# A change to a kernel

A Trainium2 kernel in raw Bass. Each change is traced through the code before it is run; then its result is given, and at the end why.

## The inputs

From the reference program:

~~~python
D_MODEL = 1024
BATCH = 1
SEQ = 512
DEPTH = 2
GRID_W = 64
CTX_LEN = 256
N_MIXERS = 3
DN_ALPHA = (2 * DEPTH) ** 0.25
DN_BETA = (8 * DEPTH) ** -0.25
LN_EPS = 1e-5
RK_HEAD = 64
RK_HEADS = D_MODEL // RK_HEAD
RK_DECAY_LORA = 64
RK_ICLR_LORA = 64
RK_GATE_LORA = 128
RK_DECAY_SCALE = math.exp(-0.5)
RK_GN_EPS = 64e-5
POOL_WINDOWS = (2, 4, 8, 16)
POOL_GROUP = D_MODEL // len(POOL_WINDOWS)
GDN_HEAD = 128
GDN_HEADS = D_MODEL // GDN_HEAD
GDN_CONV = 4
GDN_CHUNK = 64
GDN_NORM_EPS = 1e-6
GDN_IN = 4 * D_MODEL + 4 * GDN_HEADS
D_FF = 2816
N_EXPERTS = 8
TOP_K = 2
D_FF_EXPERT = 1408
N_RWKV_LAYERS = len(range(0, DEPTH, N_MIXERS))
N_POOL_LAYERS = len(range(1, DEPTH, N_MIXERS))
N_GDN_LAYERS = len(range(2, DEPTH, N_MIXERS))
N_DENSE_LAYERS = len(range(0, DEPTH, 2))
N_MOE_LAYERS = len(range(1, DEPTH, 2))
DEPTH_2 = 1
HEAD_DIM = 64
MIX_WIDTH = D_MODEL
WIDTH_A = MIX_WIDTH // 2
WIDTH_B = MIX_WIDTH - WIDTH_A
N_HEADS_A = WIDTH_A // HEAD_DIM
CONV_WIDTH = 3
def setup_inputs(seed=0):
    out = dict(first_inputs(seed))
    for name, value in second_inputs(seed + 1).items():
        if name != "x":
            out[name + "_2"] = value
    return out
def setup_inputs(seed=0):
    import zlib
    import numpy as np
    out = dict(_drawn_inputs(seed))
    spreads = {}
    factors = {'ctx': 5.675,
     'c_ctx': 5.844,
     'rk_w1': 3.408,
     'rk_w2': 3.507,
     'rk_k_k': 6.218,
     'rk_lnx_g': 3.09,
     'rk_lnx_b': 8.0,
     'moe_router_b': 5.662,
     'norm1_g_2': 3.198,
     'q_norm_a_2': 8.0,
     'k_norm_a_2': 8.0,
     'q_norm_b_2': 8.0,
     'k_norm_b_2': 8.0,
     'lambda_q1_2': 3.799,
     'lambda_k1_2': 3.555,
     'lambda_q2_2': 4.277,
     'lambda_k2_2': 3.64,
     'conv_b_2': 5.056}
    for name, (base, spread) in spreads.items():
        noise = np.random.default_rng([zlib.crc32(name.encode()), seed]).standard_normal(out[name].shape)
        drawn = base * np.exp(spread * noise) if base else spread * noise
        out[name] = jnp.asarray(drawn.astype(out[name].dtype))
    for name, factor in factors.items():
        out[name] = (out[name] * factor).astype(out[name].dtype)
    return out
~~~

## The kernel

This version passes the check below. Parts that the changes do not touch are left out, as marked.

~~~python
from contextlib import ExitStack
import numpy as np
from concourse import mybir
from concourse.bass import AP, IndirectOffsetOnAxis, ds
F32 = mybir.dt.float32
I32 = mybir.dt.int32
F32R = mybir.dt.float32r
ALU = mybir.AluOpType
ACT = mybir.ActivationFunctionType
AX = mybir.AxisListType.X
P = 128
D = 1024
KT = D // P
SEQ = 512
CTX = 256
TOK = CTX + SEQ
HALF = TOK // 2
BANK = 512
# ... lines 19 to 26 left out
GW = SEQ + (TT - 1) * P
# ... lines 28 to 57 left out
KEPT = CONST["mS"][0]
class Marks:
    def __init__(self, sem, names, first=0):
        self.sem, self.names, self.next, self.first = sem, list(names), 0, first
        assert len(set(self.names)) == len(self.names)
    def at(self, name, it=0):
        return it * len(self.names) + self.names.index(name) + (1 + self.first)
# ... lines 65 to 68 left out
    def did(self, name):
        assert self.names[self.next % len(self.names)] == name, (name, self.names[self.next % len(self.names)])
        self.next += 1
        return self.sem, 1
# ... lines 73 to 97 left out
        self.nc, self.ring, self.width = nc, ring, width
# ... lines 99 to 109 left out
        ring = self.ring
# ... lines 111 to 132 left out
    EARLY, HALF = 9, FT // 2
    def __init__(self, kernel, ctx, name, up=FT):
        self.nc, self.ring, self.name, self.UP = kernel.nc, kernel.ring, name, up
        self.hi, self.lo = ([ctx.enter_context(self.nc.sbuf_tensor(f"sb_{q}_{name}{i}", [P, 2 * KT * P], F32R)) for i in range(2)]
                            for q in ("hi", "lo"))
        self.w_hi, self.w_lo, self.half, self.x_hi, self.x_lo = (
            kernel.sem(f"{name}_{q}") for q in ("weights_leading", "weights_rest", "half_used", "hidden_leading", "hidden_rest"))
# ... lines 140 to 146 left out
        n, at, width = self.where(item)
        before = item - 2
# ... lines 149 to 157 left out
        n, at, width = self.where(item)
# ... lines 159 to 161 left out
    def up(self, pe, ps, n, hi, lo, entered=None):
        ring, s, w_hi, w_lo = self.ring, n % SLOTS, self.hi[n % 2], self.lo[n % 2]
# ... lines 164 to 175 left out
        ring, n = self.ring, self.UP + c
# ... lines 177 to 199 left out
    def __init__(self, kernel, ctx, name, src, own, gamma, beta, layer, scale, shift, SQ, R, H, HH=None, HL=None):
        self.k, self.nc, self.src, self.own, self.SQ, self.R, self.H, self.HH, self.HL = kernel, kernel.nc, src, own, SQ, R, H, HH, HL
# ... lines 202 to 206 left out
        self.pe_m = kernel.marks(name + "_pe", ["mean"] * center + ["var", "wide"])
# ... lines 208 to 210 left out
        self.dve_m = kernel.marks(name + "_dve", (["s01", "s23", "s03"] + [f"c{k}" for k in range(KT)] if center else
                                                  ["q7", "q6", "s67", "q5", "s57"]) + ["by"] + ["scaled"] * center + ["plus", "rec"]
                                  + [x for k in range(KT + 2) for x in [f"n{k}"] * (k < KT) + [f"h{k - 2}"] * (k >= 2 and k % 2 == 0)]
                                   * (HH is not None))
# ... lines 215 to 219 left out
        ps, src, SQ, mean = self.k.ps, self.src, self.SQ, self.k.con("mean")
# ... lines 221 to 241 left out
        S, dve_m, act_m = self.nc.scalar, self.dve_m, self.act_m
# ... lines 243 to 251 left out
    def scalar(self, act, weights, ahead=None):
        S, dve_m, act_m = self.nc.scalar, self.dve_m, self.act_m
# ... lines 254 to 268 left out
        V, SQ, R, src, own, dve_m, act_m, ps = (self.nc.vector, self.SQ, self.R, self.src, self.own, self.dve_m, self.act_m, self.k.ps)
# ... lines 270 to 298 left out
        V, src, own, dve_m, act_m = self.nc.vector, self.src, self.own, self.dve_m, self.act_m
# ... lines 300 to 316 left out
        self.k, self.nc, self.src, self.gamma, self.beta, self.SQ, self.R = kernel, kernel.nc, src, gamma, beta, SQ, R
        self.layer, self.scale, self.shift = layer, scale, shift
        tiles = range(KT)
        self.pe_m, self.act_m, self.dve_m, self.pool_m = (Marks(sem, names, at) for sem, names, at in zip(kernel.norm_sems, (
            ["mean", "var", "wide"], [f"q{k}" for k in tiles] + ["root"] + [f"x{k}" for k in tiles],
            ["s01", "s23", "s03"] + [f"c{k}" for k in tiles] + ["rec"] + [f"n{k}" for k in tiles] + [f"h{k}" for k in tiles],
            ["s45"]), kernel.normed))
# ... lines 324 to 328 left out
        ps, src, SQ, mean = self.k.ps, self.src, self.SQ, self.k.con("mean")
        for x, part in enumerate((src[:, 6, :], src[:, 7, :], SQ[:, 2, :], SQ[:, 0, :])):
# ... lines 331 to 346 left out
        S, src, dve_m, act_m = self.nc.scalar, self.src, self.dve_m, self.act_m
# ... lines 348 to 358 left out
        V, src, SQ, R, ps, dve_m, act_m = self.nc.vector, self.src, self.SQ, self.R, self.k.ps, self.dve_m, self.act_m
# ... lines 360 to 372 left out
        mod = self.k.mod
# ... lines 374 to 394 left out
def project(pe, ring, ps, n, m_tiles, k_tiles, moving, width=BANK, between=None):
# ... lines 396 to 405 left out
class Kernel:
    def __init__(self, nc, A):
        self.nc, self.A = nc, A
        self.ctx = ExitStack()
        self.held = []
    def sb(self, ctx, name, *shape):
        return ctx.enter_context(self.nc.sbuf_tensor("sb_" + name, [P, *shape], F32))
    def right(self, ctx, name):
        return ctx.enter_context(self.nc.sbuf_tensor("sb_" + name, [P, KT, SEQ], F32, side="right"))
    def before(self, name, *shape):
        with self.nc.sbuf_tensor(f"sb_{name}", [P, *shape], F32) as early:
            pass
        return early
    def shared(self, ctx, name, *shape):
        with self.nc.sbuf_tensor(f"sb_{name}", [P, *shape], F32) as whole:
            pass
        return whole, ctx.enter_context(self.nc.sbuf_tensor(f"sb_{name}_rest", [P, *shape], F32R))
    def marks(self, name, names, first=0):
        return Marks(self.sem(name), names, first)
    def sem(self, name):
        sem = self.nc.alloc_semaphore(name=name)
        self.held.append(sem)
        return sem
# ... lines 429 to 432 left out
    def col(self, name, i=0, n=1):
        a = COLS[name][0] + i
        return self.par[:, a:a + n]
    def con(self, name, i=0, n=P):
        a = CONST[name][0] + i
        return self.cst[:, a:a + n] if a < KEPT else self.masks[:, a - KEPT:a - KEPT + n]
    def keep_warm(self, pe, bank, products, width=BANK):
        for _ in range(products):
            pe.matmul(self.ps[:, bank, 0:width], self.con("ones"), self.cst[:, 0:width], start=True, stop=True)
# ... lines 442 to 461 left out
            self.cst = self.sb(ctx, "consts", KEPT)
            self.mod = self.sb(ctx, "mod", 3, 48, 2)
            self.tiny = self.sb(ctx, "tiny", 8)
            self.cs = self.sb(ctx, "c_silu", 3, KT, 2)
            self.ps = ctx.enter_context(nc.psum_tensor("ps", [P, 8, BANK], F32))
# ... lines 467 to 486 left out
    def rwkv(self):
        YG = xr = self.B0
        with ExitStack() as mix:
            TW, TA, TG = self.sb(mix, "tw", TOK), self.sb(mix, "ta", TOK), self.sb(mix, "tg", SEQ)
            KV1 = self.sb(mix, "kv1", 2, TOK)
# ... lines 492 to 505 stand in the diff
        R = SEQ // GRID_W
        s_par, s_cst, s_silu, s_turn, s_mod = (
            self.sem(q) for q in ("params_in", "consts_in", "silu_c", "ada_turned", "mod_first"))
# ... lines 509 to 526 stand in the diff
            XKH = st.enter_context(nc.sbuf_tensor("sb_xk_hi", [P, KT, TOK], F32R))
            XH, XL, whole = (XKH, XVH), (XKL, XVL), (xk, xv)
            lw = [b[:, :, :].rearrange("p a n -> p (a n)")[:, 0:KT * P] for b in (KV0, KV1, row)]
            GW = row[:, 2:4, :].rearrange("p a n -> p (a n)")
            WIDE = xx[:, 0, 0:KT * 32].rearrange("p (k n) -> p k n", n=32)
# ... lines 532 to 538 stand in the diff
            def grid(t, k):
                return t[:, k, CTX:TOK].rearrange("p (r c) -> p r c", c=GRID_W)
            with nc.Block() as block:
                @block.sync
                def _(sp):
                    sp.dma_start(self.par[:, :], A["params"]).then_inc(s_par, 16)
                    for c in range(NADA):
                        if c == 6:
# ... lines 547 to 565 stand in the diff
                        sp.dma_start(ring.all[:, i * CHUNK:(i + 1) * CHUNK], A["w_r"][i]).then_inc(s_wr[i], 16)
                @block.tensor
                def _(pe):
                    pe.wait_ge(s_silu, 2)
                    for c in range(NADA):
                        pe.wait_ge(s_in[c], 16)
                        for kt in range(4):
                            both = WIDE[:, 4 * (c % 2) + kt, :]
                            w = first[c][:, kt * BANK:(kt + 1) * BANK].rearrange("p (a g n) -> p a g n", g=4, n=32)
                            for g in range(4):
# ... lines 576 to 596 stand in the diff
                            last = kv_tile(c, m, k)
                        return last
                    def first_two(m, done):
                        for k in range(KT):
                            pe.wait_ge(s_xl[m], k + 1)
                            for c in range(2):
                                last = kv_tile(c, m, k)
# ... lines 604 to 618 stand in the diff
                    first_two(0, s_kd)
                    pe.wait_ge(act_m.sem, act_m.at("g"))
                    first_two(1, s_vd)
                    for c in range(2, KT):
                        pe.wait_ge(s_wl, c + 1)
                        pe.wait_ge(s_k, c - 1)
                        kv(c, 0).then_inc(s_kd, 1)
                        pe.wait_ge(s_v, c - 1)
# ... lines 627 to 632 stand in the diff
                                out = ps[:, 4 * (c % 2) + i, HALF:HALF + P].rearrange("p (a n) -> p a n", n=32)
                                for g in range(4):
                                    last = pe.matmul(out[32 * g:32 * g + 32], self.con("ones", 0, 32), acc[:, :, g, :], start=True, stop=True)
                        last.then_inc(s_vd, 1)
                @block.scalar
                def _(act):
                    act.wait_ge(s_par, 16)
                    for v in range(2):
                        S.activation(WIDE.rearrange("p k (a v) -> p k a v", v=2)[:, :, :, v],
                                     self.col(("c", "cc")[v], 0, KT).unsqueeze(2).broadcast_to([P, KT, 16]), ACT.Silu).then_inc(s_silu, 1)
                    for v in range(2):
                        S.activation(self.cs[:, :, :, v], self.col(("c", "cc")[v], 0, 24).rearrange("p (a k) -> p a k", a=3),
                                     ACT.Silu).then_inc(s_silu, 1)
                    act.wait_ge(s_mod, 4)
                    act.wait_ge(s_x, 32)
                    for k in range(4, KT):
                        for who, a, b in ((1, 0, CTX), (0, CTX, TOK)):
# ... lines 650 to 664 stand in the diff
                    def keys(c):
                        b = c % 2
                        act.wait_ge(s_kd, c + 1)
                        if c >= 2:
                            act.wait_ge(s_kst[b], (c // 2) * 16)
# ... lines 670 to 676 stand in the diff
                            o, src = dst[:, :], ps[:, 6, :]
                        S.activation(o, src, f).then_inc(*act_m.did(name))
                    weights(0)
                    weights(1)
                    lora(0, "w", TW, ACT.Tanh)
                    features(0)
# ... lines 683 to 688 stand in the diff
                        b = c % 2
                        if c >= 2:
                            keys(c)
# ... lines 692 to 699 stand in the diff
                    for q in (*ring.used, *ring.drained):
                        pool.sem_inc(q, 1)
                    pool.wait_ge(s_hd, 4)
                    pool.wait_ge(s_ha, 4)
                    for f, c in ((slice(0, 4), 0), (slice(4, 8), CTX - 1)):
                        G.tensor_scalar(xx[:, f, c:c + 1], h[:, f, c:c + 1], -1.0, None, ALU.mult).then_inc(s_shp, 1)
                    for k, c in ((0, 0), (1, 0), (2, GRID_W - 1), (3, GRID_W - 1)):
                        last = G.tensor_scalar(grid(xx, k)[:, :, c:c + 1], grid(h, k)[:, :, c:c + 1], -1.0, None, ALU.mult)
                    last.then_inc(s_shp, 1)
                    for f, at in ((slice(4, 6), CTX), (slice(6, 8), TOK - GRID_W)):
                        G.tensor_scalar(xx[:, f, at:at + GRID_W], h[:, f, at:at + GRID_W], -1.0, None, ALU.mult).then_inc(s_shp, 1)
                    for k in range(4, KT):
# ... lines 712 to 727 stand in the diff
                        V.memset(self.tiny[:, i:i + 1], eps)
                    dve.wait_ge(s_par, 16)
                    for b in range(4):
                        dve.wait_ge(s_sum, 2 * b + 2)
                        V.transpose(row[:, b, 0:P], ps[:, b, 0:P]).then_inc(s_turn, 1)
                        dve.wait_ge(s_turn, b + 1)
# ... lines 734 to 749 left out
                    dve.wait_ge(s_ha, 4)
                    V.tensor_tensor(xx[:, 4:8, 0:CTX - 1], h[:, 4:8, 1:CTX], h[:, 4:8, 0:CTX - 1], ALU.subtract).then_inc(s_shd, 1)
                    def mix(mu, dst, k, a):
                        return V.scalar_tensor_tensor(out=dst[:, k, :], in0=xx[:, k, a:TOK], scalar=self.col("mu", mu * 8 + k),
                                                      in1=h[:, k, a:TOK], op0=ALU.mult, op1=ALU.add)
                    dve.wait_ge(s_shd, 6)
                    def rest_of(m, k):
                        dve.wait_ge(s_xh[m], k + 1)
# ... lines 758 to 775 stand in the diff
                    rest_of(0, KT - 1)
# ... lines 777 to 787 stand in the diff
                        if c >= 2:
                            dve.wait_ge(s_kst[b], (c // 2) * 16)
                        if c in SUM_AT:
                            at = 16 + 4 * SUM_AT[c]
                            for i in range(4):
                                V.transpose(ACC[i][:, 0:P], ps[:, 4 * b + i, HALF:HALF + P]).then_inc(s_turn, 1)
                            dve.wait_ge(s_turn, 4 + SUM_AT[c] + 4)
                            V.tensor_tensor(mod[:, 0, at:at + 16, 0].rearrange("p (i a) -> p i a", a=4),
                                            row[:, :, 0:P].rearrange("p i (a n) -> p i a n", n=32)[:, :, :, 0],
# ... lines 797 to 815 stand in the diff
                                    dve.wait_ge(s_acc, KT * cb + kt)
                                    V.scalar_tensor_tensor(out=ACC[cb % 4], in0=w, scalar=scale, in1=ACC[cb % 4], op0=ALU.mult,
                                                           op1=ALU.add).then_inc(s_acc, 1)
                    dve.wait_ge(s_mod, 6)
                    V.tensor_scalar(mod[:, 0, 32:40, 0], mod[:, 0, 32:40, 0], 1.0, None, ALU.add)
    def pairs(self, TW, TA, TG, YG, xr, s_wr, s_kst):
        nc, A, ring, ps = self.nc, self.A, self.ring, self.ps
        V, S, G = nc.vector, nc.scalar, nc.gpsimd
# ... lines 824 to 882 left out
        spare = [("receptance", 0, divmod(j, 4)) for j in range(turn, 4 * 6)] + values + [
# ... lines 884 to 1201 left out
                        def at(d):
                            return slice(chunk_at(n, d), chunk_at(n, d) + CH)
# ... lines 1204 to 1209 left out
                                pe.wait_ge(f_pool.sem, f_pool.at("R", p))
# ... lines 1211 to 1325 left out
                                act.wait_ge(f_pool.sem, f_pool.at("A", p - 1))
# ... lines 1327 to 1436 left out
                                    dve.wait_ge(f_pool.sem, f_pool.at("R", p - 1))
# ... lines 1438 to 1506 left out
        ring = self.ring
# ... lines 1508 to 1510 left out
    def residual(self, name, src, n, m_tiles, k_tiles, moving, layer, gate, alpha, load_x=None, parts=False):
# ... lines 1512 to 1524 left out
    def residual_block(self, name, src, n, m_tiles, k_tiles, moving, layer, gate, alpha, load_x, split):
        nc, ring, ps, X = self.nc, self.ring, self.ps, self.X
        T = X if alpha is None else self.T
        V = nc.vector
# ... lines 1529 to 1590 left out
    def norm(self, name, src, gamma, beta, layer, scale, shift):
        with ExitStack() as st:
            SQ, R = self.sb(st, name + "sq", KT, SEQ), self.sb(st, name + "r", SEQ)
# ... lines 1594 to 1607 left out
    def rwkv_out(self):
        self.residual("wo", self.A["w_o"], 4, 2, KT, lambda k: self.B0[:, k, :], 0, 16, ALPHA, load_x=self.A["xT"], parts=True)
    def ffn(self):
        nc, A, ring, ps, H, X, mod = self.nc, self.A, self.ring, self.ps, self.H, self.X, self.mod
        S, V = nc.scalar, nc.vector
        silu_m = [self.sem(f"ffn_silu{s}") for s in range(SLOTS)]
        s_zero = self.sem("rows_zeroed")
# ... lines 1615 to 1620 stand in the diff
            HID, REST = self.shared(st, "hid", FT, SEQ)
            G, ACC = self.sb(st, "silu", SLOTS, SEQ), self.sb(st, "ada_acc", 2, BANK)
            AW = [H[:, 4 * i:4 * i + 4, :].rearrange("p k n -> p (k n)") for i in range(2)]
            def ada_load(sp, j):
                for half in range(2):
                    if j:
                        sp.wait_ge(s_ada, KT * (j - 1) + 4 * half + 4)
                    sp.dma_start(AW[half], A["w_ada"][NB + 2 * j + half]).then_inc(s_aw[half], 16)
            def ada_scale(dve, j):
                if j >= 2:
                    dve.wait_ge(s_asum, j - 1)
                for kt in range(KT):
# ... lines 1633 to 1635 left out
                    if kt == 0:
                        V.tensor_scalar(ACC[:, j % 2, :], w, scale, None, ALU.mult).then_inc(s_ada, 1)
                    else:
                        dve.wait_ge(s_ada, KT * j + kt)
                        V.scalar_tensor_tensor(out=ACC[:, j % 2, :], in0=w, scalar=scale, in1=ACC[:, j % 2, :], op0=ALU.mult,
                                               op1=ALU.add).then_inc(s_ada, 1)
            def ada_sum(pe, j):
# ... lines 1643 to 1656 stand in the diff
            HH, HL = FEAT[:, 0:KT, :], FEAT[:, KT:2 * KT, :]
            NORM = self.before("ffn_squares", KT + 1, SEQ)
            EARLY = st.enter_context(nc.sbuf_tensor("sb_ffn_early", [P, flow.EARLY, SEQ], F32R))
            enter = Entry(self, st, "ln00", self.T, self.T, self.col("lng", 0, 8), self.col("lnb", 0, 8), 0, 32, 24,
                          NORM[:, 0:KT, :], NORM[:, KT, :], H, HH, HL)
# ... lines 1662 to 1762 left out
    def pool(self):
        nc, ring, ps, X, T = self.nc, self.ring, self.ps, self.X, self.T
        V, S = nc.vector, nc.scalar
        R, WIDE = SEQ // GRID_W, GRID_W + 2 * PADW
# ... lines 1767 to 1770 left out
        dve_m = self.marks("pool_dve", [f"n{k}" for k in order] + [x for g in groups for x in
                                                                  [f"s{g}.{i}" for i in range(g + 1)] + [f"mean{g}", f"pooled{g}"]] + ["gps"])
# ... lines 1773 to 1868 left out
    def experts(self):
        nc, A, ring, ps, H = self.nc, self.A, self.ring, self.ps, self.H
# ... lines 1871 to 1879 left out
        V, S = nc.vector, nc.scalar
# ... lines 1881 to 1888 left out
        rounded, parts = ([self.sem(f"moe_w_{q}{s}") for s in range(SLOTS)] for q in ("rounded", "parts"))
# ... lines 1890 to 1893 left out
        pe_m = trip_marks("moe_pe", [f"up{c}" for c in range(5)] + ["t0", "up5", "up6", "t1", "up7", "t2", "x0", "x1"]
                          + [f"down{j}" for j in range(DOWN)])
        act_m = trip_marks("moe_act", [f"silu{c}" for c in range(5)] + ["t0", "silu5", "silu6", "t1", "silu7", "t2", "x0", "x1"]
                           + [f"y{j}" for j in range(DOWN)])
        dve_m = trip_marks("moe_dve", [f"hid{c}" for c in range(5)] + ["t0", "hid5", "hid6", "t1", "hid7", "t2", "x0", "x1"])
# ... lines 1899 to 1901 left out
        with ExitStack() as st:
# ... lines 1903 to 1905 left out
            G, HR = self.sb(st, "esilu", 2, HCOL), self.sb(st, "hid_rows", FE)
# ... lines 1907 to 2291 left out
    def collect(self):
        nc, A, ps, T, X = self.nc, self.A, self.ps, self.T, self.X
        V, S = nc.vector, nc.scalar
        YA, YB = self.B0, self.H
        s_in = [self.sem(f"moe_back{t}") for t in range(TT)]
        s_t, s_pe, s_left = self.sem("moe_T"), self.sem("moe_turned"), self.sem("first_bank_read")
        dve_m = self.marks("collect_dve", [f"{q}{t}" for t in range(TT) for q in ("a", "b")])
# ... lines 2299 to 2337 left out
    def attention(self):
        nc, A, ring, ps, X, T, H, mod = self.nc, self.A, self.ring, self.ps, self.X, self.T, self.H, self.mod
        V, S = nc.vector, nc.scalar
        with ExitStack() as st:
            NORM = self.before("qkv_squares", KT + 1, SEQ)
# ... lines 2343 to 2353 left out
    def qkv(self, QK, VV, lam, NORM, s_g):
        nc, A, ring, ps, H = self.nc, self.A, self.ring, self.ps, self.H
        V, S = nc.vector, nc.scalar
        NV = 4
        s_vo, s_sq, s_sum, s_root, s_rec = (self.sem(f"qkv_{q}") for q in ("vout", "sq", "sums", "root", "rec"))
# ... lines 2359 to 2364 left out
        with nc.sbuf_tensor("sb_qkv_hh", [P, KT, SEQ], F32R, side="right") as HH:
            with nc.sbuf_tensor("sb_qkv_hl", [P, KT, SEQ], F32R, side="right") as HL:
                pass
        self.T, self.B0 = self.right(self.t, "t_more"), self.right(self.b, "b0_more")
        with ExitStack() as st:
# ... lines 2370 to 2377 stand in the diff
                    for c in range(ALL):
# ... lines 2379 to 2396 left out
                def _(pe):
# ... lines 2398 to 2401 left out
                    def values(c, tiles):
                        half = c % 2
                        for q in tiles:
                            for k in range(4):
                                kt, at = 4 * half + k, k * BANK
# ... lines 2407 to 2524 left out
    def heads(self, QK, VV, lam, O, s_g):
        nc, ps = self.nc, self.ps
        V, S, G = nc.vector, nc.scalar, nc.gpsimd
# ... lines 2528 to 2530 left out
        OUT, OUTB, WIDE = 6, 7, 5
# ... lines 2532 to 2554 left out
                                   (dve_names, "scale", tile_at(n, WIDE_A)), (dve_names, "oa", tile_at(n, OUT_A)),
# ... lines 2556 to 2768 left out
    def convffn(self):
        nc, A, ring, ps, X, H, mod = self.nc, self.A, self.ring, self.ps, self.X, self.H, self.mod
# ... lines 2771 to 2776 left out
        with ExitStack() as st:
            HID, REST = self.shared(st, "chid", FT, SEQ)
            UP = self.sb(st, "up", SLOTS, 2, SEQ + 2)
# ... lines 2780 to 2790 stand in the diff
                    return EARLY[:, k, :]
                k -= flow.EARLY
                return HH[:, k, :] if k < KT else HL[:, k - KT, :]
# ... lines 2794 to 3019 left out
~~~

## The check

Each version is built for the chip and then run in the instruction-level simulator with its race detector on. The run must end, and the outputs must be finite and agree with the reference within bounds. A version can fail by a data race, a semaphore race, a deadlock, NaN or inf, wrong values, a read of memory that it has not written, or a refusal by the build. The simulator fills memory that was never written with NaN and refuses most reads of bytes that still belong to an earlier tile. The race detector takes semaphore waits and drains, with what follows from them, as order. Queue order serves between TensorE's matmuls and transposes, except in the row-tile case below; on another engine it does not order a compute instruction's write after an earlier compute instruction's read, whatever the distance. It also counts as data races, when nothing orders them, two engines on one PSUM bank and 32-partition quadrant, reads included; two matmuls from different row tiles of one tiling mode into one bank and quadrant; and two Pool instructions in which different Q7 cores both read or both write the same 16 partitions, the cores being counted from each operand's start partition. A wait on an engine's compute instruction covers its earlier compute instructions. Most reads of SBUF or PSUM bytes last written under another tensor's name are refused, padding included.

## Change 1, to the kernel above

~~~diff
--- before.py
+++ after.py
@@ -492,14 +492,15 @@
             s_kst = [self.sem(f"kv_stored{i}") for i in range(2)]
             s_wr = [self.sem(f"w_r_in{i}") for i in range(KT // 2)]
             with ExitStack() as parts:
-                XKL, XVL, XVH = (parts.enter_context(self.nc.sbuf_tensor(f"sb_{n}", [P, KT, TOK], F32R)) for n in ("xk_lo", "xv_lo", "xv_hi"))
+                XKL, XVL, XVH, SPARE = (parts.enter_context(self.nc.sbuf_tensor(f"sb_{n}", [P, KT, TOK], F32R))
+                                        for n in ("xk_lo", "xv_lo", "xv_hi", "kv_spare"))
             with ExitStack() as xs:
                 xk, xv = self.sb(xs, "xk", KT, TOK), self.sb(xs, "xv", KT, TOK)
                 h, xx = self.sb(xs, "h", KT, TOK), self.sb(xs, "xx", KT, TOK)
-                self.opening(h, xx, xk, xv, xr, TW, TA, TG, s_wr, KV1, s_kst, XKL, XVL, XVH)
+                self.opening(h, xx, xk, xv, xr, TW, TA, TG, s_wr, KV1, s_kst, XKL, XVL, XVH, SPARE)
             self.pairs(TW, TA, TG, YG, xr, s_wr, s_kst)
         self.give_back()
-    def opening(self, h, xx, xk, xv, xr, TW, TA, TG, s_wr, KV1, s_kst, XKL, XVL, XVH):
+    def opening(self, h, xx, xk, xv, xr, TW, TA, TG, s_wr, KV1, s_kst, XKL, XVL, XVH, SPARE):
         nc, A, ring, ps, mod = self.nc, self.A, self.ring, self.ps, self.mod
         S, V, G = nc.scalar, nc.vector, nc.gpsimd
         NR, NADA = KT // 2, 8
@@ -509,18 +510,21 @@
         s_in = [self.sem(f"open_w_in{i}") for i in range(NADA)]
         s_x, s_lw, s_hd, s_ha = self.sem("x_in"), self.sem("lora_in"), self.sem("h_dve"), self.sem("h_act")
         s_shd, s_shp = self.sem("shift_dve"), self.sem("shift_pool")
-        dve_m = self.marks("mix_dve", [f"{q}{k}" for q in ("xw", "xa", "xk", "xv") for k in range(KT)] + ["xr"])
-        pe_m = self.marks("mix_pe", [f"{q}{k}" for q in ("w", "a") for k in range(KT)] + ["g"])
+        dve_m = self.marks("mix_dve", [f"{q}{k}" for q in ("xa",) for k in range(KT)] + ["xg"]
+                           + [f"{q}{k}" for q in ("xk", "xv") for k in range(KT)] + ["xr"])
+        pe_m = self.marks("mix_pe", ["w"] + [f"a{k}" for k in range(KT)] + ["g"])
         act_m = self.marks("mix_act", ["w", "a", "g"])
         s_sum, s_k, s_v = self.sem("ada_summed"), self.sem("k_copied"), self.sem("v_copied")
-        s_kd, s_vd, s_lg, s_gw = (self.sem(q) for q in ("k_summed", "v_summed", "lora_gate_in", "lora_gate_scaled"))
+        s_kd, s_vd, s_lg, s_gw = (self.sem(q) for q in ("k_summed", "v_summed", "lora_gate_in", "lora_scaled"))
         s_wh, s_wl = self.sem("kv_weights_leading"), self.sem("kv_weights_rest")
         s_xh, s_xl = [self.sem(f"{q}_leading") for q in ("xk", "xv")], [self.sem(f"{q}_rest") for q in ("xk", "xv")]
         s_aw, s_acc = [self.sem(f"ada_rest_in{i}") for i in range(3)], self.sem("ada_rest_steps")
         CHUNK = 2 * KT * P
+        spare = SPARE[:, :, :].rearrange("p k n -> p (k n)")
         raw = [ring.all[:, 2 * b * CHUNK:(2 * b + 1) * CHUNK] for b in range(2)]
-        w_lo = [ring.parts[:, 2 * b * CHUNK:(2 * b + 1) * CHUNK] for b in range(2)]
-        w_hi = [ring.parts[:, (2 * b + 1) * CHUNK:(2 * b + 2) * CHUNK] for b in range(2)]
+        raw.append(xx[:, :, :].rearrange("p k n -> p (k n)")[:, CHUNK:2 * CHUNK])
+        w_lo = [ring.parts[:, 2 * b * CHUNK:(2 * b + 1) * CHUNK] for b in range(2)] + [spare[:, CHUNK:2 * CHUNK]]
+        w_hi = [ring.parts[:, (2 * b + 1) * CHUNK:(2 * b + 2) * CHUNK] for b in range(2)] + [spare[:, 2 * CHUNK:3 * CHUNK]]
         with ExitStack() as st:
             KV0, row = self.sb(st, "kv0", 2, TOK), self.sb(st, "ada_row", 4, BANK)
             KV = (KV0, KV1)
@@ -532,7 +536,8 @@
             first = [ring.buf[s][:, 0:2048] for s in range(3)]
             first += [xk[:, :, :].rearrange("p k n -> p (k n)")[:, i * 2048:(i + 1) * 2048] for i in range(3)]
             first += [xv[:, :, :].rearrange("p k n -> p (k n)")[:, i * 2048:(i + 1) * 2048] for i in range(2)]
-            AW = [xx[:, :, :].rearrange("p k n -> p (k n)")[:, i * 2048:(i + 1) * 2048] for i in range(3)]
+            AW = [xx[:, :, :].rearrange("p k n -> p (k n)")[:, i * 1024:(i + 1) * 1024] for i in range(2)]
+            AW.append(self.sb(st, "ada_third", 1024)[:, :])
             ACC = [row[:, i, :] for i in range(4)]
             SUM_AT = {3: 0, 6: 4}
             SCALE_AT = {0: (0, 1), 1: (2, 3), 3: (4, 5), 4: (6, 7)}
@@ -547,19 +552,22 @@
                             sp.dma_start(h[:, :, 0:CTX], A["ctxT"]).then_inc(s_x, 16)
                             sp.dma_start(h[:, :, CTX:TOK], A["xT"]).then_inc(s_x, 16)
                         sp.dma_start(first[c], A["w_ada"][c]).then_inc(s_in[c], 16)
-                    sp.dma_start(self.cst[:, :], A["consts"][:, 0:KEPT]).then_inc(s_cst, 16)
                     for i in range(2):
                         sp.dma_start(lw[i], A["w_lora1"][i]).then_inc(s_lw, 16)
-                    for c in range(KT):
-                        if c < 2:
-                            sp.wait_ge(s_sum, (1, 3)[c])
+                    for c in range(2):
+                        sp.wait_ge(s_sum, (1, 3)[c])
+                        sp.dma_start(raw[c], A["w_kv"][c]).then_inc(s_in[c], 16)
+                    sp.wait_ge(s_mod, 4)
+                    sp.dma_start(lw[2], A["w_lora1"][2]).then_inc(s_lg, 16)
+                    sp.dma_start(self.cst[:, :], A["consts"][:, 0:KEPT]).then_inc(s_cst, 16)
+                    for c in range(2, KT):
+                        if c == 2:
+                            sp.wait_ge(pe_m.sem, pe_m.at("w"))
+                            sp.wait_ge(dve_m.sem, dve_m.at("xr"))
                         else:
-                            sp.wait_ge(s_kd, c - 1)
-                            sp.wait_ge(s_vd, c - 1)
-                        sp.dma_start(raw[c % 2], A["w_kv"][c]).then_inc(s_in[c], 16)
-                        if c == 1:
-                            sp.wait_ge(s_mod, 4)
-                            sp.dma_start(lw[2], A["w_lora1"][2]).then_inc(s_lg, 16)
+                            sp.wait_ge(s_kd, c - 2)
+                            sp.wait_ge(s_vd, c - 2)
+                        sp.dma_start(raw[c % 3], A["w_kv"][c]).then_inc(s_in[c], 16)
                     for i in range(NR):
                         sp.wait_ge(s_kd, KT - 1 + i // 2)
                         sp.wait_ge(s_vd, KT - 1 + i // 2)
@@ -576,21 +584,19 @@
                                 last = pe.matmul(ps[32 * g:32 * g + 32, c // 2, 0:P].rearrange("p (a n) -> p a n", n=32), both, w[:, :, g, :],
                                                  start=(c % 2 == 0 and kt == 0), stop=(c % 2 == 1 and kt == 3))
                         last.then_inc(s_sum, 1)
-                    pe.wait_ge(s_cst, 16)
-                    self.keep_warm(pe, 7, 8)
                     def lora(i, k, src, spans):
                         for b, (c, d) in enumerate(spans):
-                            last = pe.matmul(ps[:, 2 * i + b, 0:d - c], lw[i][:, k * P:(k + 1) * P], src[:, k, c:d],
+                            last = pe.matmul(ps[:, 2 * i + b if i < 2 else 6, 0:d - c], lw[i][:, k * P:(k + 1) * P], src[:, k, c:d],
                                              start=(k == 0), stop=(k == KT - 1))
                         return last
                     def kv_tile(c, m, k):
-                        b = c % 2
+                        b, at = c % 2, c % 3
                         w = slice((2 * k + m) * P, (2 * k + m + 1) * P)
                         for hf in range(2):
                             out, span = ps[:, 4 * b + 2 * m + hf, 0:HALF], slice(hf * HALF, (hf + 1) * HALF)
-                            pe.matmul(out, w_hi[b][:, w], XL[m][:, k, span], start=(k == 0), stop=False)
-                            pe.matmul(out, w_lo[b][:, w], XH[m][:, k, span], start=False, stop=False)
-                            last = pe.matmul(out, w_hi[b][:, w], XH[m][:, k, span], start=False, stop=(k == KT - 1))
+                            pe.matmul(out, w_hi[at][:, w], XL[m][:, k, span], start=(k == 0), stop=False)
+                            pe.matmul(out, w_lo[at][:, w], XH[m][:, k, span], start=False, stop=False)
+                            last = pe.matmul(out, w_hi[at][:, w], XH[m][:, k, span], start=False, stop=(k == KT - 1))
                         return last
                     def kv(c, m):
                         for k in range(KT):
@@ -604,15 +610,28 @@
                                 if k == KT - 1:
                                     last.then_inc(done, 1)
                     pe.wait_ge(s_lw, 32)
-                    for i, (q, need, src) in enumerate((("w", "xw", xk), ("a", "xa", xv))):
-                        for k in range(KT):
-                            pe.wait_ge(dve_m.sem, dve_m.at(f"{need}{k}"))
-                            lora(i, k, src, ((0, HALF), (HALF, TOK))).then_inc(*pe_m.did(f"{q}{k}"))
+                    for k in range(KT):
+                        if k < 4:
+                            pe.wait_ge(s_hd, k + 1)
+                        else:
+                            pe.wait_ge(s_ha, k - 3)
+                        for b in range(2):
+                            pe.matmul(ps[:, b, 0:HALF], lw[0][:, k * P:(k + 1) * P], h[:, k, b * HALF:(b + 1) * HALF], start=(k == 0), stop=False)
+                    pe.wait_ge(s_gw, KT)
+                    pe.wait_ge(s_shd, 6)
+                    for k in range(KT):
+                        pe.wait_ge(s_shp, k + 2 if k >= 4 else 3)
+                        for b in range(2):
+                            last = pe.matmul(ps[:, b, 0:HALF], GW[:, k * P:(k + 1) * P], xx[:, k, b * HALF:(b + 1) * HALF],
+                                             start=False, stop=(k == KT - 1))
+                    last.then_inc(*pe_m.did("w"))
+                    for k in range(KT):
+                        pe.wait_ge(dve_m.sem, dve_m.at(f"xa{k}"))
+                        lora(1, k, xv, ((0, HALF), (HALF, TOK))).then_inc(*pe_m.did(f"a{k}"))
                     pe.wait_ge(s_lg, 16)
-                    pe.wait_ge(s_gw, KT)
+                    pe.wait_ge(dve_m.sem, dve_m.at("xg"))
                     for k in range(KT):
-                        pe.matmul(ps[:, 6, :], lw[2][:, k * P:(k + 1) * P], h[:, k, CTX:TOK], start=(k == 0), stop=False)
-                        last = pe.matmul(ps[:, 6, :], GW[:, k * P:(k + 1) * P], xx[:, k, CTX:TOK], start=False, stop=(k == KT - 1))
+                        last = lora(2, k, xr, ((0, SEQ),))
                     last.then_inc(*pe_m.did("g"))
                     pe.wait_ge(s_wl, 2)
                     pe.wait_ge(act_m.sem, act_m.at("w"))
@@ -627,6 +646,7 @@
                         last = kv(c, 1)
                         if c in SUM_AT:
                             pe.wait_ge(s_acc, KT * (SUM_AT[c] + 4))
+                            pe.wait_ge(s_cst, 16)
                             pe.wait_ge(s_k, c + 1)
                             for i in range(4):
                                 acc = ACC[i].rearrange("p (a g n) -> p a g n", g=4, n=32)
@@ -650,15 +670,17 @@
                             last = S.activation(h[:, k, a:b], h[:, k, a:b], ACT.Identity, bias=mod[:, 0, k, who:who + 1],
                                                 scale=mod[:, 0, 8 + k, who:who + 1])
                         last.then_inc(s_ha, 1)
+                    act.wait_ge(s_lw, 32)
+                    for k in range(KT):
+                        S.activation(GW[:, k * P:(k + 1) * P], lw[0][:, k * P:(k + 1) * P], ACT.Identity,
+                                     scale=self.col("mu", 8 + k)).then_inc(s_gw, 1)
                     def weights(c):
                         act.wait_ge(s_in[c], 32)
-                        if c >= 2:
-                            act.wait_ge(s_kd, c - 1)
-                            act.wait_ge(s_vd, c - 1)
-                        S.activation(w_hi[c % 2], raw[c % 2], ACT.Copy).then_inc(s_wh, 1)
+                        if c >= 3:
+                            act.wait_ge(s_kd, c - 2)
+                            act.wait_ge(s_vd, c - 2)
+                        S.activation(w_hi[c % 3], raw[c % 3], ACT.Copy).then_inc(s_wh, 1)
                     def features(m):
-                        if m:
-                            act.wait_ge(pe_m.sem, pe_m.at("g"))
                         for k in range(KT):
                             act.wait_ge(dve_m.sem, dve_m.at(f"x{'kv'[m]}{k}") if m == 0 else dve_m.at("xr"))
                             S.activation(XH[m][:, k, :], whole[m][:, k, :], ACT.Copy).then_inc(s_xh[m], 1)
@@ -670,7 +692,7 @@
                         S.activation(KV[b][:, 0, :].rearrange("p (a n) -> p a n", a=2), ps[:, 4 * b:4 * b + 2, 0:HALF],
                                      ACT.Copy).then_inc(s_k, 1)
                     def lora(i, name, dst, f):
-                        act.wait_ge(pe_m.sem, pe_m.at(name if name == "g" else f"{name}{KT - 1}"))
+                        act.wait_ge(pe_m.sem, pe_m.at(f"a{KT - 1}" if name == "a" else name))
                         if i < 2:
                             o, src = dst[:, :].rearrange("p (a b) -> p a b", a=2), ps[:, 2 * i:2 * i + 2, 0:HALF]
                         else:
@@ -683,6 +705,7 @@
                     lora(1, "a", TA, ACT.Copy)
                     lora(2, "g", TG, ACT.Sigmoid)
                     features(1)
+                    weights(2)
                     keys(0)
                     keys(1)
                     for c in range(KT):
@@ -692,8 +715,8 @@
                         act.wait_ge(s_k, c + 1)
                         act.wait_ge(s_v, c + 1)
                         act.dma_start(A["kv_rows"][c], KV[b][:, :, :].rearrange("p a n -> p (a n)")).then_inc(s_kst[b], 16)
-                        if c + 2 < KT:
-                            weights(c + 2)
+                        if c + 3 < KT:
+                            weights(c + 3)
                     act.wait_ge(s_kst[0], 16 * NR)
                 @block.gpsimd
                 def _(pool):
@@ -712,16 +735,12 @@
                         to, back = (CTX + GRID_W, CTX) if k < 6 else (CTX, CTX + GRID_W)
                         n = SEQ - GRID_W
                         G.tensor_tensor(xx[:, k, to:to + n], h[:, k, back:back + n], h[:, k, to:to + n], ALU.subtract).then_inc(s_shp, 1)
-                    pool.wait_ge(s_lg, 16)
-                    for k in range(KT):
-                        G.tensor_scalar(GW[:, k * P:(k + 1) * P], lw[2][:, k * P:(k + 1) * P], self.col("mu", 5 * 8 + k), None,
-                                        ALU.mult).then_inc(s_gw, 1)
+                    pool.wait_ge(pe_m.sem, pe_m.at("g"))
                     pool.wait_ge(dve_m.sem, dve_m.at("xr"))
-                    pool.wait_ge(pe_m.sem, pe_m.at("g"))
-                    for n in range(16):
+                    for n in range(32):
                         if n >= 3:
-                            pool.wait_ge(s_acc, 4 * (n - 2))
-                        pool.dma_start(AW[n % 3], A["w_ada"][NADA + n]).then_inc(s_aw[n % 3], 16)
+                            pool.wait_ge(s_acc, 2 * (n - 2))
+                        pool.dma_start(AW[n % 3], A["w_ada"][NADA + n // 2][:, n % 2 * 1024:(n % 2 + 1) * 1024]).then_inc(s_aw[n % 3], 16)
                 @block.vector
                 def _(dve):
                     for i, eps in enumerate((LN_EPS, GN_EPS, RMS_EPS)):
@@ -758,18 +777,18 @@
                         V.tensor_tensor(XL[m][:, k, :], whole[m][:, k, :], XH[m][:, k, :].bitcast(F32), ALU.subtract).then_inc(s_xl[m], 1)
                     def weights(c):
                         dve.wait_ge(s_wh, c + 1)
-                        V.tensor_tensor(w_lo[c % 2], raw[c % 2], w_hi[c % 2].bitcast(F32), ALU.subtract).then_inc(s_wl, 1)
+                        V.tensor_tensor(w_lo[c % 3], raw[c % 3], w_hi[c % 3].bitcast(F32), ALU.subtract).then_inc(s_wl, 1)
                     dve.wait_ge(s_sum, NADA)
                     for k in range(KT):
                         dve.wait_ge(s_shp, k + 2 if k >= 4 else 3)
                         if k == 4:
                             weights(0)
-                        mix(1, xk, k, 0).then_inc(*dve_m.did(f"xw{k}"))
-                    for k in range(KT):
                         mix(4, xv, k, 0).then_inc(*dve_m.did(f"xa{k}"))
                     weights(1)
                     for k in range(KT):
-                        dve.wait_ge(pe_m.sem, pe_m.at(f"w{k}"))
+                        last = mix(5, xr, k, CTX)
+                    last.then_inc(*dve_m.did("xg"))
+                    for k in range(KT):
                         mix(2, xk, k, 0).then_inc(*dve_m.did(f"xk{k}"))
                         if k:
                             rest_of(0, k - 1)
@@ -777,11 +796,13 @@
                     for k in range(KT):
                         dve.wait_ge(pe_m.sem, pe_m.at(f"a{k}"))
                         mix(3, xv, k, 0).then_inc(*dve_m.did(f"xv{k}"))
+                    dve.wait_ge(pe_m.sem, pe_m.at("g"))
                     for k in range(KT):
                         last = mix(0, xr, k, CTX)
                     last.then_inc(*dve_m.did("xr"))
                     for k in range(KT):
                         rest_of(1, k)
+                    weights(2)
                     for c in range(KT):
                         b = c % 2
                         dve.wait_ge(s_vd, c + 1)
@@ -797,19 +818,19 @@
                                             self.col("adab", at, 16).rearrange("p (i a) -> p i a", a=4), ALU.add).then_inc(s_mod, 1)
                         V.tensor_copy(KV[b][:, 1, :].rearrange("p (a n) -> p a n", a=2),
                                       ps[:, 4 * b + 2:4 * b + 4, 0:HALF]).then_inc(s_v, 1)
-                        if c + 2 < KT and c not in SCALE_AT:
-                            weights(c + 2)
+                        if c + 3 < KT and c not in SCALE_AT:
+                            weights(c + 3)
                         for turn, cb in enumerate(SCALE_AT.get(c, ())):
                             if turn == 1:
-                                weights(c + 2)
+                                weights(c + 3)
                             if cb == 4:
                                 dve.wait_ge(s_vd, 4)
                                 dve.wait_ge(s_mod, 5)
                             for kt in range(KT):
-                                n = 2 * cb + kt // 4
-                                if kt % 4 == 0:
+                                n = 4 * cb + kt // 2
+                                if kt % 2 == 0:
                                     dve.wait_ge(s_aw[n % 3], 16 * (n // 3 + 1))
-                                w, scale = AW[n % 3][:, kt % 4 * BANK:kt % 4 * BANK + BANK], self.cs[:, 0, kt, 0:1]
+                                w, scale = AW[n % 3][:, kt % 2 * BANK:kt % 2 * BANK + BANK], self.cs[:, 0, kt, 0:1]
                                 if kt == 0:
                                     V.tensor_scalar(ACC[cb % 4], w, scale, None, ALU.mult).then_inc(s_acc, 1)
                                 else:
@@ -1615,6 +1636,8 @@
         s_aw = [self.sem(f"ada_later_in{i}") for i in range(2)]
         s_ada, s_asum, s_mod, s_scaled = (self.sem(f"ffn_{q}") for q in ("ada_scaled", "ada_summed", "ada_added", "x_scaled"))
         NB, UP = 24, 16
+        s_turned = self.sem("ffn_ada_turned")
+        TURNED = [self.con(q) for q in ("hsum", "hmean")]
         def steps(n):
             return [(c % SLOTS, c // SLOTS, c) for c in range(n)]
         with ExitStack() as st:
@@ -1643,14 +1666,17 @@
                 pe.wait_ge(s_ada, KT * (j + 1))
                 if j >= 2:
                     pe.wait_ge(s_mod, j - 1)
-                for n in range(4):
-                    last = pe.matmul(ps[:, 6 + j % 2, 2 * n:2 * n + 2], ACC[:, j % 2, n * P:(n + 1) * P], self.con("ones", 0, 2),
-                                     start=True, stop=True)
+                for g in range(4):
+                    part = ACC[:, j % 2, :].rearrange("p (a g n) -> p a g n", g=4, n=32)[:, :, g, :]
+                    last = pe.matmul(ps[32 * g:32 * g + 32, 6 + j % 2, 0:P].rearrange("p (a n) -> p a n", n=32), self.con("ones", 0, 32),
+                                     part, start=True, stop=True)
                 last.then_inc(s_asum, 1)
             def ada_add(dve, j):
                 layer, at = 1 + j // 12, 4 * (j % 12)
                 dve.wait_ge(s_asum, j + 1)
-                V.tensor_tensor(mod[:, layer, at:at + 4, 0], ps[:, 6 + j % 2, 0:8].rearrange("p (a b) -> p a b", b=2)[:, :, 0],
+                V.transpose(TURNED[j % 2], ps[:, 6 + j % 2, 0:P]).then_inc(s_turned, 1)
+                dve.wait_ge(s_turned, j + 1)
+                V.tensor_tensor(mod[:, layer, at:at + 4, 0], TURNED[j % 2].rearrange("p (a n) -> p a n", n=32)[:, :, 0],
                                 self.col("adab", 48 * layer + at, 4), ALU.add).then_inc(s_mod, 1)
             flow = Stream(self, st, "ffn")
             FEAT = st.enter_context(nc.sbuf_tensor("sb_ffn_features", [P, 2 * KT, SEQ], F32R))
@@ -2370,8 +2396,9 @@
             SQ, R = H, self.sb(st, "qk_r", SEQ)
             sums, spread = self.sb(st, "head_sums", 16, 32), self.sb(st, "head_spread", 16, P)
             tab, oh, row = self.sb(st, "tab", 12), self.sb(st, "onehot", 1024), self.sb(st, "biasrow", 1024)
+            enter = Entry(self, st, "rms1", self.X, H, self.col("n1g", 0, 8), None, 2, 8, 0, NORM[:, 0:KT, :], NORM[:, KT, :], H, HH, HL)
+            self.sb(st, "qkv_gap", 1080)
             flow = Stream(self, st, "qkv", ALL)
-            enter = Entry(self, st, "rms1", self.X, H, self.col("n1g", 0, 8), None, 2, 8, 0, NORM[:, 0:KT, :], NORM[:, KT, :], H, HH, HL)
             with nc.Block() as block:
                 @block.sync
                 def _(sp):
@@ -2780,11 +2807,12 @@
             CV, PC = self.sb(st, "cv", SLOTS, 2, SEQ), self.sb(st, "convw", FT, 8)
             flow = Stream(self, st, "conv")
             HH = st.enter_context(nc.sbuf_tensor("sb_conv_hh", [P, KT, SEQ], F32R))
-            NORM = self.before("conv_squares", KT + 1, SEQ)
+            NORM = self.before("conv_squares", KT, SEQ)
+            self.h.close()
+            HL = st.enter_context(nc.sbuf_tensor("sb_conv_hl", [P, KT, SEQ], F32R))
+            enter = Entry(self, st, "rms2", X, H, self.col("n2g", 0, 8), None, 2, 32, 24, NORM, None, H, HH, HL)
+            enter.R = self.before("conv_root", SEQ)
             EARLY = st.enter_context(nc.sbuf_tensor("sb_conv_early", [P, flow.EARLY, SEQ], F32R))
-            self.h.close()
-            HL = self.h.enter_context(nc.sbuf_tensor("sb_conv_hl", [P, KT, SEQ], F32R, side="right"))
-            enter = Entry(self, st, "rms2", X, H, self.col("n2g", 0, 8), None, 2, 32, 24, NORM[:, 0:KT, :], NORM[:, KT, :], H, HH, HL)
             s_pc, s_o = self.sem("convw_in"), [self.sem(f"stored{c}") for c in range(KT)]
             def hidden_hi(k):
                 if k < flow.EARLY:
~~~

### Trace

1. Hunks in order.
- rwkv/opening head: new F32R name `SPARE` (4th of `parts`); marks renamed (`xw`, `w0..7` gone; `xg`, `w` new); third weight set `raw[2]`, `w_lo[2]`, `w_hi[2]`.
- `AW`: two 1024-wide pieces of `xx` plus new `ada_third`.
- SP: `cst` load moved after `lw[2]`; kv loads rotate over 3 with new waits.
- PE: `s_cst` wait and `keep_warm` removed; "w" is now `lw[0]`·h + `GW`·xx into banks 0,1; "g" uses `xr` into bank 6; `kv_tile` uses `c % 3`; `s_cst` wait placed in `SUM_AT`.
- ACT: writes `GW` from `lw[0]`; `features(1)` loses its "g" wait; weights at `c % 3`.
- Pool: `GW` scaling removed; 32 half loads on `s_aw`.
- DVE: `xw` mixes removed, `mix(5, xr)` added, "g" wait added, scaling by halves.
- ffn: `ada_sum` regrouped, `TURNED` written into constants.
- qkv, convffn: allocation order changed.

2. Aliases. Each buffer is 8×768×4 = 24576 B, so `XKL`/`xk`, `XVL`/`xv`, `XVH`/`h`, `SPARE`/`xx` share bytes. `CHUNK` = 2048. `raw[2]` is xx elements 2048..4095, the same bytes as `w_lo[2]`; `w_hi[2]` is 4096..6143; `AW[0..1]` are 0..2047. The four ranges are otherwise disjoint. `raw[2]` is written by DMA under `xx` and read under `xx`; DVE then overwrites it as `SPARE`, and PE reads `SPARE`. Sets 0 and 1 use the same in-place form.

3. `GW` lies on `row[:, 2:4, :]`, which `V.transpose(row[:, b, 0:P], ...)` writes and the mod additions read. ACT writes it after `act.wait_ge(s_mod, 4)`, the count SP uses before loading `lw[2]` into `row[:, 0:2]`; the increments of `s_mod` for these four are left out. `act.wait_ge(s_lw, 32)` covers `lw[0]`, and `s_par` covers `mu`. The column `8 + k` is mu 1, the old `mix(1, ...)`, so lw·(h + mu·xx) is preserved over all TOK columns (two spans of 384).

4. PE "w". Are banks 0,1 free of the DVE transposes of `ps[:, b, 0:P]`? PE waits `s_hd`/`s_ha`; `h` is built from `mod`, which follows the transposes through `dve.wait_ge(s_turn, b + 1)`. For k=0 the link is `s_hd` ≥ 1 on DVE, later in its queue; a wait on an engine's compute instruction covers its earlier compute instructions. The xx half waits `s_gw` 8, `s_shd` 6 and `s_shp` 3 (k<4) or 6..9. Pool increments: 2+1+2 = 5, then k=4..7 give 6..9, which matches. `start` only at k=0 per bank, stop at the last xx matmul.

5. PE "g". Waits `s_lg` and `xg`; reads `xr[:, k, 0:512]`, out `ps[:, 6, 0:512]`. DVE rewrites `xr` with mix 0 after `pe_m.at("g")`, closing that write-after-read. Marks order on DVE: xa0..7, xg, xk, xv, xr equals the list; PE: w, a0..7, g likewise. The old writes to `xk` waited on `w{k}`; PE now reads `xk` only as `first[3..5]`, covered by `dve.wait_ge(s_sum, NADA)`.

6. Removed wait in `features(1)`. `XVH` overwrites `h`. ACT has already waited "g" inside `lora(2, ...)`, which covers "w", and waits `xr` for DVE's reads. Its own earlier accesses to `h` are covered through `s_ha` waited by DVE. Pool's reads are covered by `s_shp` 9. No gap.

7. `raw[2]` first load (c=2). SP waits "w" (PE reads of xx) and `xr` (last DVE read of xx). `WIDE` in `xx[:, 0, 0:256]` is outside the range. ACT `weights(2)` waits `s_in[2]` 32 (16 from `first[2]`, 16 here); `first[2]` was waited at 16 by PE long before, so the count is unambiguous. `w_hi[2]` overwrites xx bytes, ordered through that DMA. DVE `weights(2)` waits `s_wh` 3.

8. Rotation. `first_two` gives `s_kd` 1,2 and `s_vd` 1,2; c gives c+1. Load c=3 waits `s_kd`,`s_vd` ≥ 1 (c=0 done); c=5 waits 3 (c=2); c=7 waits 5 (c=4). PE's c−3 products followed `s_wl`, so ACT and DVE reads of `raw` are covered. ACT's `s_wh` order 0,1,2,3..7 and DVE's `s_wl` order are ascending; DVE calls `weights(c+3)` for c=0,1,3,4 at turn 1 and c=2 directly, giving 3..7. Final `w_r` loads: ring set 0 last serves c=6 (`s_kd` 7), set 1 c=7 (8), and `KT - 1 + i // 2` is 7,7,8,8.

9. Deadlock? ACT `weights(2)` needs SP, which needs "w", `xr`; `xr` needs "g", which needs `xg`, `s_lg`; none waits on `weights(2)`. `s_xl[1]` comes before DVE's `weights(2)`. PE at c=3 waits `s_wl` 4 (DVE c=0, turn 1) and `s_acc` 32 (cb 0..3, DVE c=0,1). DVE `cb == 4` at c=3 waits `s_vd` 4, already met. PE c=6 waits `s_wl` 7 (DVE c=3) and `s_acc` 64 (DVE c=4, whose `weights(7)` needs ACT c=4 with `s_vd` 5). No cycle.

10. AW stream. Piece n = 4cb + kt//2 is consumed by steps 2n+1, 2n+2 of `s_acc`. Load n reuses the slot of n−3, done at 2(n−3)+2 = 2(n−2): n=3 waits 2, n=31 waits 58. DVE waits 16(n//3+1): n=31 gives slot 1, 176, the 11th load. Data: chunk `NADA + 2cb + kt//4`, half (kt//2)%2, offset kt%2·512 equals the old kt%4·512. Pool's first loads follow "g" and `xr`. `ACC` overwrites `lw[2]` and `GW` after DVE's "g" wait.

11. `cst` moved late. Printed readers in opening: `self.con("ones", 0, 32)` at c=3, now behind `pe.wait_ge(s_cst, 16)`. DVE lines 734–749 are left out.

12. ffn. The four matmuls write different quadrants of bank 6+j%2, `start=True` each; the Trainium skill, PSUM — Partial Sum Buffer, states that the clearing acts per bank and quadrant and that column tiles may share a bank. The 32×32 block transpose takes out[32g+i, a·32+n] to row 32g+n, column a·32+i, so column 0 holds feature a·128+32g+n, the old layout. The transpose-to-add read waits `s_turned`. Is the write of `TURNED[j % 2]` at j=2 ordered after the read at j=0 on the same engine? DVE waits `s_asum` 3, and PE issued that after `pe.wait_ge(s_mod, j - 1)` = 1, so it is. Whether `hsum`/`hmean` lie below `KEPT` and have later readers is in lines left out.

13. qkv and convffn. `Entry` tiles, the 4320 B gap and the moved `HL` change which bytes `NORM`, `H`, `flow` and `EARLY` alias. `conv_root` now shares bytes with `EARLY`, as `NORM` did; `HL` sits over `NORM` and possibly over `H`. `enter.R` is set after construction; the printed vector method takes `self.R` at call. The waits and addresses deciding these are left out; a space total cannot be formed, the net growth in opening being 4 KiB.

14. Weighing. No printed line shows a fault: counts, marks and rotations agree. The riskiest new access is the DMA into `raw[2]` over `xx`/`SPARE`, closed by `sp.wait_ge(dve_m.sem, dve_m.at("xr"))` with the "w" wait at c=2 and `s_vd` c−2 later. Residual risk lies in the unprinted aliasing of step 13 and in space. A pass is expected.

Verdict before the run: it passes the check (chance of passing: 62 in 100).

### Result

The version failed with a data race.

~~~text
PsumBankConflict: PSUM bank conflict (core 0): PE WRITE(ps) and the earlier DVE READ(ps) both use PSUM bank 4, partitions 0-31, and nothing orders them: the earlier instruction is DVE instruction #123 and engine PE is only synchronized with DVE instructions through #122.
Prior Instruction I-1619 : DVE StreamTranspose wait:S[kv_stored1]>=16 out=[dt.float32@sb_ada_row_set:[[2048, 128], [1, 128]]] in=[dt.float32@ps_set+2432:[[4096, 128], [1, 128]]]  update:S[ada_turned]++1
Current Instruction I-855 :  PE Matmult wait:S[k_copied]>=4 out=[dt.float32@ps_set+2048:[[4096, 128], [1, 384]]] in=[dt.float32r@sb_xk_lo_set:[[6144, 128], [1, 384]], dt.float32r@sb_kv_spare_set+4096:[[6144, 128], [1, 128]]] start_tensor_calc=True stop_tensor_calc=False tile_size=(128, 128) tile_position=(0, 0) 
~~~

## Trying a fix

PE and DVE meet in bank 4. The matmul waits `k_copied` >= 4 (`s_k` at `c - 1`) and reads `kv_spare` at 4096, which is `w_hi[2]`: it is `kv(5, 0)`. DVE #123 reads column 2432 = 4*512 + 384, the first transpose of `SUM_AT` at c=3. Formerly DVE called `weights(5)` in its turn c=3, after those transposes, so PE's `s_wl` >= 6 covered them. `weights(c + 3)` moves that call to turn c=2, before them, and `s_k` >= 4 does not cover them, since ACT raises it before it waits `s_v` for 4. `s_v` >= 4 covers them, but stands after `kv(5, 0)`. The repair must order both transposes, banks 4 and 5, before that product. Taking the `s_v` wait first serves every c without a new count. The c=6 transposes have no later product here.

~~~diff
--- before.py
+++ after.py
@@ -642,6 +642,6 @@
                         pe.wait_ge(s_wl, c + 1)
                         pe.wait_ge(s_k, c - 1)
+                        pe.wait_ge(s_v, c - 1)
                         kv(c, 0).then_inc(s_kd, 1)
-                        pe.wait_ge(s_v, c - 1)
                         last = kv(c, 1)
                         if c in SUM_AT:
~~~

DVE's copy with `s_v` = 4 follows the c=3 transposes, so PE's wait at c=5 covers bank 4 and bank 5. No cycle arises: that copy needs `s_vd` 4, `s_acc` work already ordered and a store of c=1, all earlier than `kv(5, 0)`. No count or space changes. The remaining risk is a second fault hidden behind this one, in the late constants, the transposes into `TURNED` or the moved allocations of qkv and convffn, whose readers are partly left out. Chance of passing: 77 in 100.

The patched version passed the check.

The run confirms the order: DVE's `s_v` count for c=3 covers the transposes, so the fault is cured; the patched version was not run on a chip. It orders more than needed, since `kv(c, 0)` leaves the banks that this copy reads alone. It gives up that overlap at every c from 2, but keeps the third weight set. By the printed code a narrower repair is a wait on `s_turn` for 8 before `kv(5, 0)` alone.

## Why change 1 failed

The deciding rule is that two engines on one PSUM bank and quadrant must be ordered even at disjoint columns. The check applies it, and the Trainium skill, PSUM — Partial Sum Buffer, agrees. Before the change the `s_wl` wait gave this order as a side effect, because `weights(c + 2)` stood after the transposes in DVE's queue.

On a chip an overlap raises `PSUM_COLLISION` and can corrupt the read, by that page. The 96 matmuls of c=4 lie between, so how often it would occur is unknown (not run).

The trace in hindsight. No step visited the PSUM banks of the kv loop. Step 8 followed the rotation for the SBUF weight sets only. It recorded "DVE calls `weights(c+3)` for c=0,1,3,4 at turn 1 and c=2 directly" and checked that the `s_wl` counts ascend. It did not ask what else `pe.wait_ge(s_wl, c + 1)` had ordered. Step 9 paired `s_wl` 4 with DVE trip 0 and `s_wl` 7 with trip 3, but only to look for a cycle. Step 11 looked at the c=3 sums only for `s_cst`.

The printed code was sufficient: it shows the banks on both sides, the place of each `s_v` wait and the trip from which each `s_wl` count now comes.

Step 14, "No printed line shows a fault", was false, and the access it called riskiest was not the one reported. The trace named no second fault, and the passing run of the patched version showed none.

To carry over. When a change moves an increment to an earlier place in its engine's queue, as a deeper prefetch can, list the accesses between its new place and its old one. Check that each of them that conflicts with what the waiting engine does behind its wait, PSUM bank reads at other columns included, is still ordered against it.
